# A change to a kernel

A Trainium2 kernel in raw Bass. Each change is traced through the code before it is run; then its result is given, and at the end why.

## The inputs

From the reference program:

~~~python
D_MODEL = 1024
BATCH = 1
SEQ = 1024
DEPTH = 1
DEC_BATCH = 8
DEC_SEQ = 4
PAST_LEN = 512
PAGE_SIZE = 128
N_HEADS_ATT = 8
HEAD_DIM = 64
D_ATT = N_HEADS_ATT * HEAD_DIM
D_CONV = D_MODEL - D_ATT
CONV_WIDTH = 31
Q_BLOCK = 128
D_IN = 3 * D_ATT + N_HEADS_ATT + 2 * D_CONV
PEER_HEADS = 8
PEER_N_KEYS = 128
PEER_N_EXPERTS = PEER_N_KEYS * PEER_N_KEYS
PEER_QUERY_DIM = 256
PEER_HALF = PEER_QUERY_DIM // 2
PEER_TOPK = 16
PEER_TOKEN_BLOCK = 128
EPS = 1e-6
FORGET_BIAS_INIT = 3.0
kernel_name = 'hymba_fox_conformer_peer_adaln_step'
~~~

The reference program's inputs, by name, type and shape:

~~~text
x_prompt: float32 [1, 1024, 1024]
x_sample: float32 [8, 4, 1024]
c_prompt: float32 [1, 1024]
c_sample: float32 [8, 1024]
cache_k: float32 [1, 40, 128, 8, 64]
cache_v: float32 [1, 40, 128, 8, 64]
cache_logf: float32 [1, 40, 128, 8]
state_conv: float32 [1, 8, 30, 512]
page_table: int32 [8, 4]
norm1_g: float32 [1, 1024]
norm2_g: float32 [1, 1024]
w_ada: float32 [1, 1024, 6144]
b_ada: float32 [1, 6144]
w_in: float32 [1, 1024, 2568]
b_f: float32 [1, 8]
b_glu: float32 [1, 1024]
q_norm_g: float32 [1, 64]
k_norm_g: float32 [1, 64]
conv_w: float32 [1, 31, 512]
conv_b: float32 [1, 512]
conv_ln_g: float32 [1, 512]
conv_ln_b: float32 [1, 512]
w_o: float32 [1, 1024, 1024]
peer_w_query: float32 [1, 1024, 2048]
peer_sub_keys: float32 [1, 8, 2, 128, 128]
peer_u: float32 [1, 16384, 1024]
peer_v: float32 [1, 16384, 1024]
~~~

## The kernel

This version passes the check below. Parts that the changes do not touch are left out, as marked.

~~~python
from contextlib import ExitStack
import concourse.bass as bass
from concourse import mybir
F32 = mybir.dt.float32
BF16 = mybir.dt.bfloat16
I32 = mybir.dt.int32
U32 = mybir.dt.uint32
ALU = mybir.AluOpType
ACT = mybir.ActivationFunctionType
X = mybir.AxisListType.X
P = 128
D = 1024
DC = D // P
SEQ = 1024
NB = SEQ // P
NS = 8
QS = 4
TS = NS * QS
H = 8
HD = 64
DA = H * HD
CC = 4
W = 31
# ... lines 24 to 27 left out
AUG = HD + 2
def rows(t):
    return TS if isinstance(t, int) and t == 0 else P
class Own:
    def __init__(self, eng, sem):
        self.eng, self.sem, self.base, self.n = eng, sem, 0, 0
    def start(self, base):
        self.base, self.n = base, 0
    def step(self, ins):
        ins.then_inc(self.sem, 1)
        self.n += 1
    def settle(self):
        self.eng.wait_ge(self.sem, self.base + self.n)
    def carry(self):
        self.eng.sem_inc(self.carrier, 1)
    def do(self, ins):
        self.step(ins)
        self.settle()
def condition(nc, I, S, K):
    with ExitStack() as ctx:
        sb = lambda n, s, d=F32: ctx.enter_context(nc.sbuf_tensor(n, s, d))
        sem = lambda n: ctx.enter_context(nc.semaphore(n))
# ... lines 50 to 53 left out
        gS, gate, gate_s = sb("gS", [P, 2, DC, TS]), sb("gate", [P, 2, D]), sb("gate_s", [TS, 2, D])
# ... lines 55 to 63 left out
        modT, sgT, ident = K["modT"], K["sgT"], K["ident"]
# ... lines 65 to 146 left out
def project(nc, I, O, S, K):
    with ExitStack() as ctx:
        sb = lambda n, s, d=F32: ctx.enter_context(nc.sbuf_tensor(n, s, d))
        sem = lambda n: ctx.enter_context(nc.semaphore(n))
        w_in = sb("w_in", [P, DC, DIN])
        xb = sb("xb", [P, D])
# ... lines 153 to 163 left out
        qTb = sb("qTb", [P, H, P])
        kTb = sb("kTb", [P, H, P])
        eg = sb("eg", [P, CC, P])
        uT = sb("uT", [P, CC, P])
# ... lines 168 to 175 left out
        w_sem, small_in, x_in = sem("p_w"), sem("p_small"), sem("p_x")
# ... lines 177 to 185 left out
        own_v, own_a, own_p, cst = sem("p_ownv"), sem("p_owna"), sem("p_ownp"), sem("p_cst")
        OV, OA = 17, 1
        OVN, OAN = 4, 1
        ident = K["ident"]
# ... lines 190 to 478 left out
def sampled(nc, I, O, S, K):
    NP = 4
    with ExitStack() as ctx:
        sb = lambda n, s, d=F32: ctx.enter_context(nc.sbuf_tensor(n, s, d))
        sem = lambda n: ctx.enter_context(nc.semaphore(n))
        psum = lambda n: ctx.enter_context(nc.psum_tensor(n, [P, 512], F32))
# ... lines 485 to 492 left out
        qT = sb("s_qT", [P, CC, TS])
# ... lines 494 to 511 left out
        Pm = sb("Pm", [P, 2, 512 + TS])
# ... lines 513 to 521 left out
        small_in, idx_ready, cst, own_v = sem("s_small"), sem("s_idx"), sem("s_cst"), sem("s_own")
        k_in = [sem(f"s_k{i}") for i in range(2)]
# ... lines 524 to 526 left out
        q_ready, s_done, masks_done, m_ready, e_done = sem("s_q"), sem("s_s"), sem("s_mk"), sem("s_m"), sem("s_e")
# ... lines 528 to 530 left out
        ident = K["ident"]
# ... lines 532 to 543 left out
        def _(pool):
# ... lines 545 to 567 left out
            at = lambda n: bass.IndirectOffsetOnAxis(idx[:, n:n + 1], 0)
# ... lines 569 to 577 left out
        def _(act):
# ... lines 579 to 584 left out
            def soft(g):
                act.wait_ge(m_ready, g + 1)
                act.activation(Pm[:, g, 0:512], SG[g][:, :], ACT.Exp, bias=sm[:, g, 2:3], accum_out=sm[:, g, 3:4])
                act.activation(Pm[:, g, 512:], So[:, g, :], ACT.Exp, bias=sm[:, g, 2:3],
                               accum_out=sm[:, g, 4:5]).then_inc(e_done, 1)
# ... lines 590 to 595 left out
        def _(v):
            own = Own(v, own_v)
            v.wait_ge(pt_in, 16)
            v.wait_ge(cst, 8)
            own.do(v.tensor_copy(lanef[:, :], lane[:, :]))
            v.tensor_scalar(idx[:, :], pt[:, :], float(P), lanef[:, 0:1], ALU.mult, ALU.add).then_inc(idx_ready, 1)
# ... lines 602 to 607 left out
            v.wait_ge(cst, 14)
# ... lines 609 to 615 left out
            v.sem_inc(q_ready, 1)
            def keys(n):
# ... lines 618 to 622 left out
                for c in range(0, CC, 2):
                    v.wait_ge(kt_done, CC * n + c + 1)
                    if n >= 2:
                        v.wait_ge(s_done, n - 1)
                    v.tensor_copy(KT[:, n % 2, c, :], T[c % 2][:, :]).then_inc(kt_dve, 1)
            def soft(g):
                v.wait_ge(s_done, 4 * g + 4)
# ... lines 630 to 634 left out
                v.tensor_scalar(sm[:, g, 2:3], sm[:, g, 5:6], -1.0, None, ALU.mult).then_inc(m_ready, 1)
                v.wait_ge(e_done, g + 1)
                own.do(v.tensor_tensor(sm[:, g, 6:7], sm[:, g, 3:4], sm[:, g, 4:5], ALU.add))
                own.do(v.reciprocal(sm[:, g, 7:8], sm[:, g, 6:7]))
            def weigh(g):
# ... lines 640 to 643 left out
                v.sem_inc(pt_ready, 1)
# ... lines 645 to 653 left out
            v.sem_inc(masks_ready, 1)
# ... lines 655 to 665 left out
        def _(pe):
# ... lines 667 to 676 left out
            def score(n):
                g, o = n // 4, slice(32 * (n % 4), 32 * (n % 4) + 32)
                hq = lambda a, m: a[:, m, :, :].rearrange("p h q -> p (h q)")
                pe.wait_ge(k_in[n % 2], 16 * NP * (n // 2 + 1))
# ... lines 681 to 697 left out
                pe.matmul(so, hq(L, n), later32[:, :], start=False, stop=True).then_inc(s_done, 1)
            def values(g):
                pe.wait_ge(e_done, g + 1)
                for j in range(NP):
                    pe.transpose(AT[:, j * P:(j + 1) * P], Pm[:, g, j * P:(j + 1) * P], ident[:, :])
                pe.transpose(SO[0:TS, 0:P], Pm[:, g, 512:], ident[:, :]).then_inc(pt_done, 1)
# ... lines 704 to 725 left out
NK = 128
TOP = 16
SLOTS = H * TOP
RING = 8
DG = 4
NG = SLOTS
NG_S = NG * TS // P
S_CONV = 2 * H
S_X1 = S_CONV + 12
S_ROUTE = S_X1 + 7
# ... lines 736 to 750 stand in the diff
        sem = lambda n: ctx.enter_context(nc.semaphore("t_" + n))
        psum = lambda n, w: ctx.enter_context(nc.psum_tensor(n, [P, w], F32))
        ring = sb("ring", [P, RING, 2 * D])
        w_o = sb("w_o", [P, DC, D])
        wq = [sb(f"wq{i}", [P, DC, 2 * NK]) for i in range(2)]
        subk = sb("subk", [P, H, 2, NK])
        V = sb("V", [P, NB, DA])
        kh = [sb(f"kh{i}", [AUG, SEQ]) for i in range(2)]
        qTb = sb("t_qT", [AUG, H, P])
        gate = [sb(f"gate{i}", [P, D]) for i in range(2)]
        h2n = sb("h2n", [P, D])
        h2c = sb("h2c", [P, D])
        xb = sb("t_xb", [P, D])
        Pm = sb("t_Pm", [P, SEQ])
        PTs = sb("t_PT", [P, SEQ])
        fT = sb("fT", [P, DC, P])
        win = sb("win", [P, CC, P + W - 1])
        yac = sb("yac", [P, CC, P])
        mask = sb("mask", [P, SEQ], BF16)
        cw = sb("cw", [P, CC, W])
        cv = sb("cv", [P, 3, CC])
# ... lines 772 to 778 left out
        idxn = sb("idxn", [P, SLOTS], I32)
        idxc = sb("idxc", [P, SLOTS], I32)
# ... lines 781 to 792 left out
        fold = sb("fold", [P, TS])
        io16 = sb("io16", [P, TOP])
        io16i = sb("io16i", [P, TOP], I32)
        top = sb("top", [P, H, TOP])
        SS, TT, YY = psum("SS", SEQ), psum("TT", SEQ), psum("YY", D)
        V0, M0 = psum("V0", 512), psum("M0", 512)
        once_in, cst, own_v, own_a = sem("once"), sem("cst"), sem("own_v"), sem("own_a")
# ... lines 800 to 810 stand in the diff
        ms_ready, r0_ready, att_ready, yn_ready = sem("ms"), sem("r0"), sem("att"), sem("yn")
        attT_done, ynT_done, attT_ready, z_ready, catc_ready = sem("attT"), sem("ynT"), sem("attTr"), sem("z"), sem("catc")
        wo_done, x1_ready, ss_ready, xs_ready, x1T_done = sem("wo"), sem("x1"), sem("ss"), sem("xs"), sem("x1T")
        fT_ready, h2_done, h2_ready = sem("fTr"), sem("h2d"), sem("h2")
        qd_done, qh_ready, sc_done, sc_ready = sem("qd"), sem("qh"), sem("scd"), sem("scr")
# ... lines 816 to 834 stand in the diff
                n = H * t + h
                if n >= 2:
# ... lines 837 to 926 stand in the diff
            def rsqrt(count, r, src, ln, out):
                act.wait_ge(ms_ready, count)
# ... lines 929 to 940 stand in the diff
                                       accum_out=mx[:, 2, s // 2:s // 2 + 1]).then_inc(e_done, 1)
                    else:
                        act.wait_ge(pt_done, n)
                        act.activation(PTs[:, 0:nk], TT[:, 0:nk], ACT.Copy).then_inc(pts_ready, 1)
                yl = PTs[0:r, 512:1024]
                if s == S_CONV + 1:
                    act.wait_ge(yT_done, t + 1)
                    act.activation(yl, M0[0:r, :], ACT.Identity, accum_out=stt[0:r, 0, 0:1]).then_inc(y_sum, 1)
                if s == S_CONV + 3:
# ... lines 950 to 957 stand in the diff
                    rsqrt(2 * t + 1, r, stt[0:r, 0, 3:4], stt[0:r, 0, 4:5], stt[0:r, 0, 5:6])
                if s == S_CONV + 8:
                    act.wait_ge(ynT_done, t + 1)
                    for c in range(CC):
                        own.step(act.activation(ez[:, c, 0:r], M0[:, c * P:c * P + r], ACT.Identity,
                                                scale=cv[:, 1, c:c + 1], bias=cv[:, 2, c:c + 1]))
                    own.settle()
                    act.activation(yac[:, :, 0:r], ez[:, :, 0:r], ACT.Exp, scale=-1.0).then_inc(z_ready, 1)
                if s == S_X1 + 1:
                    act.wait_ge(x1_ready, t + 1)
# ... lines 968 to 974 stand in the diff
                                           scale=sgT[:, 1, c, 0:1], bias=modT[:, 24 + c, 0:1])
# ... lines 976 to 989 stand in the diff
                    else:
                        act.activation(qh[:, :, :], made, ACT.Copy).then_inc(qh_ready, 1)
# ... lines 992 to 998 stand in the diff
                if s == S_GATE + 1:
                    act.wait_ge(sh_ready, t + 1)
# ... lines 1001 to 1007 stand in the diff
        @block.vector
        def _(v):
            own = Own(v, own_v)
            own.carrier = carrier_v
# ... lines 1012 to 1016 left out
            def taps(ks, r, rows_of, out_of):
                for k in ks:
                    for c in range(CC):
                        if k:
                            v.wait_ge(own.sem, own.base + own.n - CC + 1)
                            own.step(v.scalar_tensor_tensor(out_of(c), rows_of(c, k), cw[:, c, k:k + 1], out_of(c),
                                                            ALU.mult, ALU.add))
                        else:
# ... lines 1025 to 1031 stand in the diff
                    own.do(v.tensor_tensor(o, i, sgT[:, 1, c, 1:M].unsqueeze(2).to_broadcast([P, NS, QS]), ALU.mult))
                    own.do(v.tensor_tensor(o, o, modT[:, 24 + c, 1:M].unsqueeze(2).to_broadcast([P, NS, QS]), ALU.add))
                own.do(v.tensor_copy(fT[:, :, r:P].rearrange("p c (q t) -> p c q t", t=r),
                                     fT[:, :, 0:r].unsqueeze(2).to_broadcast([P, DC, P // r - 1, r])))
                v.sem_inc(fT_ready, 1)
            def choose(t, h):
                v.wait_ge(sc_ready, H * t + h + 1)
# ... lines 1039 to 1047 left out
                v.sem_inc(sc_free, 1)
# ... lines 1049 to 1074 left out
                    own.step(v.tensor_tensor(eq[:, g, :, :], eq[:, g, :, :],
                                             bix[:, g, :].unsqueeze(1).to_broadcast([P, TOP, TOP]), ALU.mult))
                own.settle()
# ... lines 1078 to 1117 stand in the diff
                        own.carry()
                        own.do(v.tensor_tensor_reduce(out=Pm[:, 0:nk], in0=SS[:, 0:nk], in1=mask[:, 0:nk], scale=1.0,
# ... lines 1120 to 1137 stand in the diff
                if s == S_CONV + 2:
                    v.wait_ge(y_sum, t + 1)
                    v.tensor_scalar(a[:, 1:2], a[:, 0:1], -1.0 / DA, None, ALU.mult).then_inc(nmu_ready, 1)
                if s == S_CONV + 4:
                    v.wait_ge(ssq_ready, t + 1)
                    v.tensor_scalar(a[:, 3:4], a[:, 2:3], 1.0 / DA, EPS, ALU.mult, ALU.add).then_inc(ms_ready, 1)
# ... lines 1144 to 1148 left out
                if s == S_CONV + 9:
                    v.wait_ge(z_ready, t + 1)
                    own.do(v.tensor_scalar(yac[:, :, 0:r], yac[:, :, 0:r], 1.0, None, ALU.add))
                    own.do(v.reciprocal(yac[:, :, 0:r], yac[:, :, 0:r]))
                    v.tensor_tensor(fT[:, CC:DC, 0:r], ez[:, :, 0:r], yac[:, :, 0:r], ALU.mult).then_inc(catc_ready, 1)
# ... lines 1154 to 1162 stand in the diff
                    v.wait_ge(ss_ready, t + 1)
                    v.tensor_scalar(a[:, 3:4], a[:, 2:3], 1.0 / D, EPS, ALU.mult, ALU.add).then_inc(ms_ready, 1)
                if s == S_X1 + 4:
# ... lines 1166 to 1172 stand in the diff
                if s == S_GATE:
                    own.do(v.tensor_copy(gs[:, 0, :], top[:, :, 0]))
                    own.do(v.tensor_tensor(top[:, :, :], top[:, :, :],
                                           gs[:, 0, :].unsqueeze(2).to_broadcast([P, H, TOP]), ALU.subtract))
                    v.sem_inc(sh_ready, 1)
                if s == S_GATE + 2:
                    v.wait_ge(eg_ready, t + 1)
                    own.do(v.tensor_reduce(gs[:, 0, :], gn[:, :, :], X, ALU.add))
# ... lines 1181 to 1191 stand in the diff
                else:
                    v.tensor_copy(gc[:, :], flat)
# ... lines 1194 to 1283 stand in the diff
                    for c in range(CC):
                        mm = pe.transpose(M0[:, c * P:c * P + r], Pm[0:r, 512 + c * P:512 + (c + 1) * P], ident[0:r, 0:r])
                    mm.then_inc(ynT_done, 1)
                if s in (S_CONV + 10, S_CONV + 11):
# ... lines 1288 to 1291 left out
                if s == S_X1 + 5:
# ... lines 1293 to 1295 left out
                    mm.then_inc(x1T_done, 1)
                if s == S_ROUTE:
                    pe.wait_ge(fT_ready, t + 1)
                    for c in range(DC):
                        mm = pe.transpose(TT[:, c * P:(c + 1) * P], fT[:, c, :], ident[:, :])
                    mm.then_inc(h2_done, 1)
# ... lines 1302 to 1308 stand in the diff
                    mm.then_inc(sc_done, 1)
                if S_ROUTE <= s < S_ROUTE + H:
# ... lines 1311 to 1316 left out
                    mm.then_inc(qd_done, 1)
            def project_out(g, chunks, r):
                for k in chunks:
                    mm = pe.matmul(TT[0:r, g * 512:(g + 1) * 512], fT[:, k, 0:r], w_o[:, k, g * 512:(g + 1) * 512],
# ... lines 1321 to 1329 stand in the diff
                                   ring[:, k % RING, D + g * 512:D + (g + 1) * 512],
                                   start=(k == 0), stop=(k == groups_of(e) - 1), skip_group_check=True)
                mm.then_inc(v_done, 1)
            def group(e, k):
                if k:
                    sums(e, k - 1)
# ... lines 1336 to 1361 stand in the diff
    with ExitStack() as ctx:
        K = {}
        for name, shape in (("ident", [P, P]), ("tri", [P, P]), ("ones", [P, P]), ("modT", [P, 48, M]),
                            ("sgT", [P, 2, DC, M])):
            K[name] = ctx.enter_context(nc.sbuf_tensor(name, shape, F32))
# ... lines 1367 to 1370 left out
_OUTS = [("y_prompt", (SEQ, D)), ("y_sample", (TS, D)), ("k_prompt", (SEQ, DA)), ("v_prompt", (SEQ, DA)),
# ... lines 1372 to 1375 left out
_SCRATCH = {"uT": (P, CC, W - 1 + SEQ), "uTs": (P, CC, TS), "qT": (AUG, H, SEQ), "kT": (AUG, H, SEQ),
            "qTs": (P, CC, TS), "kTs": (P, CC, TS), "attTs": (P, CC, TS), "x1": (NB + 1, P, D),
            "gate": (2, P, D), "gate_s": (2, TS, D)}
def kernel(**inputs):
# ... lines 1380 to 1400 left out
    feed, I = {}, {}
    for n, a in arrays.items():
        feed[f"{n}_dram"] = a = np.ascontiguousarray(a)
        I[n] = nc.dram_tensor(f"{n}_dram", a.shape, mybir.dt.from_np(a.dtype), kind="ExternalInput").ap()
    O = {n: nc.dram_tensor(f"{n}_dram_out", s, F32, kind="ExternalOutput").ap() for n, s in _OUTS}
    S = {n: nc.dram_tensor(f"{n}_scratch", s, F32, kind="Internal").ap() for n, s in _SCRATCH.items()}
    S["mask"] = nc.dram_tensor("mask_scratch", (P, 2 * SEQ - P), BF16, kind="Internal").ap()
# ... lines 1408 to 1410 left out
~~~

## The check

Each version is built for the chip and then run in the instruction-level simulator with its race detector on. The run must end, and the outputs must be finite and agree with the reference within bounds. A version can fail by a data race, a semaphore race, a deadlock, NaN or inf, wrong values, a read of memory that it has not written, or a refusal by the build. The simulator fills memory that was never written with NaN and refuses most reads of bytes that still belong to an earlier tile.

## Change 1, to the kernel above

~~~diff
--- before.py
+++ after.py
@@ -736,15 +736,16 @@
 S_GATE = S_ROUTE + H + 2
 STEPS = S_GATE + 3
 PLAN = [3] * 14 + [4] * 2 + [2, 1, 1, 1, 2, 2, 1, 1, 2, 2, 2, 2] + [2, 1, 1, 1, 1, 2, 2] + [2, 2] + [5] * 7 + [6] + [2, 2, 0]
-PLAN_S = [1] * 32 + [0] * (STEPS - 32)
 LOWEST = -3.0e38
-ONCE = 16 * 11
+ONCE = 16 * 8
 OA = 6
-OV0, OVT = 359, 341
-def before(e):
-    return 0 if isinstance(e, int) and e == 0 else NG * (e - 1) + NG_S
+OVT = 341
+def some(n):
+    return not isinstance(n, int) or n > 0
+def height(t):
+    return TS if isinstance(t, int) and t == NB else P
 def groups_of(e):
-    return NG_S if isinstance(e, int) and e == 0 else NG
+    return NG_S if isinstance(e, int) and e == NB else NG
 def tail(nc, I, O, S, K):
     with ExitStack() as ctx:
         sb = lambda n, s, d=F32: ctx.enter_context(nc.sbuf_tensor(n, s, d))
@@ -800,11 +801,11 @@
         g_in = [sem(f"g{i}") for i in range(RING)]
         quarter_copied = sem("quarter")
         idx_copied, dot_done, gelu_done, diag_done, v_done = (sem("idxc"), sem("dot"), sem("gelu"), sem("diag"), sem("v"))
-        carrier_v, carrier, ue_free, yg_done = sem("carrier_v"), sem("carrier"), sem("ue_free"), sem("yg")
+        carrier_v, carrier, yg_done = sem("carrier_v"), sem("carrier"), sem("yg")
         q_in, win_in, mask_in, x_in = sem("q_in"), sem("win_in"), sem("mask_in"), sem("x_in")
         k_in = [sem(f"k{i}") for i in range(2)]
         wq_in = [sem(f"wq{i}") for i in range(2)]
-        gate_in = [sem(f"gate{i}") for i in range(2)]
+        smp_in, gate_in = sem("smp"), sem("gate")
         x1_out, x1_in, y_out, m_out = sem("x1_out"), sem("x1_in"), sem("y_out"), sem("m_out")
         s_done, m_ready, e_done, pt_done, pts_ready, pv_done = (sem("s"), sem("m"), sem("e"), sem("pt"), sem("pts"), sem("pv"))
         conv_done, yT_done, y_sum, nmu_ready, ssq_ready = sem("conv"), sem("yT"), sem("ysum"), sem("nmu"), sem("ssq")
@@ -816,19 +817,17 @@
         idx_ready, sh_ready, eg_ready, route_ready, cur_ready = sem("idx"), sem("shr"), sem("eg"), sem("route"), sem("cur")
         sc_free, y_ready, st_in, stT_done, ue_ready = sem("scf"), sem("y"), sem("st_in"), sem("stT"), sem("ue")
         ident = K["ident"]
-        state = ring[0:120, 0, 0:2 * DA].rearrange("p (g c) -> p g c", g=2)
-        ue = ring[:, 1, 0:CC * NS * (W - 1 + QS)].rearrange("p (c n w) -> p c n w", c=CC, n=NS)
+        state = V[0:120, 0:2, :]
+        ue = V[:, 2:, :].rearrange("p b n -> p (b n)")[:, 0:CC * NS * (W - 1 + QS)]\
+            .rearrange("p (c n w) -> p c n w", c=CC, n=NS)
         modT, sgT = K["modT"], K["sgT"]
         block = ctx.enter_context(nc.Block())
         @block.sync
         def _(sp):
-            loads = ((w_o[:, :, :], I["w_o"].rearrange("(k p) n -> p k n", p=P)),
-                     (subk[:, :, :, :], I["subkT"]), (cw[:, :, :], I["conv_wT"]), (cv[:, :, :], I["conv_v"]),
-                     (fT[:, 0:CC, 0:TS], S["attTs"]), (ue[:, :, :, W - 1:], S["uTs"].rearrange("p c (n q) -> p c n q", n=NS)),
-                     (state, I["state_conv"].rearrange("n w c -> (n w) c").rearrange("(g p) c -> p g c", g=2)),
-                     (xb[0:TS, :], I["x_sample"]), (gate[0][0:TS, :], S["gate_s"][0]), (gate[1][0:TS, :], S["gate_s"][1]),
-                     (V[:, :, :], O["v_prompt"].rearrange("(b p) n -> p b n", p=P)))
-            for dst, src in loads[4:] + loads[:4]:
+            for dst, src in ((V[:, :, :], O["v_prompt"].rearrange("(b p) n -> p b n", p=P)),
+                             (cw[:, :, :], I["conv_wT"]), (cv[:, :, :], I["conv_v"]), (xb[:, :], I["x_prompt"][0:P, :]),
+                             (gate[0][:, :], S["gate"][0]), (gate[1][:, :], S["gate"][1]),
+                             (w_o[:, :, :], I["w_o"].rearrange("(k p) n -> p k n", p=P)), (subk[:, :, :, :], I["subkT"])):
                 sp.dma_start(dst, src).then_inc(once_in, 16)
             wqv = I["w_query"].rearrange("(k p) n -> p k n", p=P)
             def load_wq(t, h):
@@ -837,90 +836,99 @@
                     sp.wait_ge(qd_done, n - 1)
                 sp.dma_start(wq[n % 2][:, :, :], wqv[:, :, h * 2 * NK:(h + 1) * 2 * NK]).then_inc(wq_in[n % 2], 16)
             def load_k(t, h):
-                n, nk = H * (t - 1) + h, keys_of(t)
+                n, nk = H * t + h, keys_of(t)
                 if n >= 2:
                     sp.wait_ge(s_done, n - 1)
                 sp.dma_start(kh[n % 2][:, 0:nk], S["kT"][:, h, 0:nk]).then_inc(k_in[n % 2], 16)
             def prefetch(t):
-                b, nk = t - 1, keys_of(t)
-                if t >= 2:
-                    sp.wait_ge(s_done, H * (t - 1))
-                    sp.wait_ge(m_ready, H * (t - 1))
+                nk = keys_of(t)
+                if t:
+                    sp.wait_ge(s_done, H * t)
+                    sp.wait_ge(m_ready, H * t)
                     sp.wait_ge(conv_done, t)
-                sp.dma_start(qTb[:, :, :], S["qT"][:, :, b * P:(b + 1) * P]).then_inc(q_in, 16)
-                sp.dma_start(mask[:, 0:nk], S["mask"][:, SEQ - P - b * P:SEQ - P - b * P + nk]).then_inc(mask_in, 16)
-                sp.dma_start(win[:, :, :], S["uT"][:, :, b * P:b * P + P + W - 1]).then_inc(win_in, 16)
+                sp.dma_start(qTb[:, :, :], S["qT"][:, :, t * P:(t + 1) * P]).then_inc(q_in, 16)
+                sp.dma_start(mask[:, 0:nk], S["mask"][:, SEQ - P - t * P:SEQ - P - t * P + nk]).then_inc(mask_in, 16)
+                sp.dma_start(win[:, :, :], S["uT"][:, :, t * P:t * P + P + W - 1]).then_inc(win_in, 16)
                 load_k(t, 0)
                 load_k(t, 1)
+            def load_sampled():
+                sp.wait_ge(pv_done, H * NB)
+                sp.dma_start(state, I["state_conv"].rearrange("n w c -> (n w) c").rearrange("(g p) c -> p g c", g=2))\
+                    .then_inc(smp_in, 16)
+                sp.dma_start(ue[:, :, :, W - 1:], S["uTs"].rearrange("p c (n q) -> p c n q", n=NS)).then_inc(smp_in, 16)
+                sp.wait_ge(qd_done, H * NB)
+                sp.dma_start(fT[:, 0:CC, 0:TS], S["attTs"]).then_inc(smp_in, 16)
+                sp.wait_ge(x1_ready, NB)
+                sp.dma_start(gate[0][0:TS, :], S["gate_s"][0]).then_inc(smp_in, 16)
             def tail_io(t):
-                r = rows(t)
-                for h in range(2, H if t else 0):
-                    load_k(t, h)
+                r = height(t)
+                if t < NB:
+                    for h in range(2, H):
+                        load_k(t, h)
+                else:
+                    load_sampled()
                 if t:
                     sp.wait_ge(xs_ready, t)
                     sp.wait_ge(x1_out, 16 * t)
-                    sp.dma_start(xb[:, :], I["x_prompt"][(t - 1) * P:t * P, :]).then_inc(x_in, 16)
-                if t == 1:
-                    sp.dma_start(gate[0][:, :], S["gate"][0]).then_inc(gate_in[0], 16)
+                    sp.dma_start(xb[0:r, :], I["x_prompt"][t * P:(t + 1) * P, :] if t < NB else I["x_sample"])\
+                        .then_inc(x_in, 16)
                 load_wq(t, 0)
                 load_wq(t, 1)
                 sp.wait_ge(x1_ready, t + 1)
                 sp.dma_start(S["x1"][t, 0:r, :], xb[0:r, :]).then_inc(x1_out, 16)
                 if t:
-                    e = t - 1
                     sp.wait_ge(x1_out, 16 * (t + 1))
-                    sp.dma_start(PTs[0:rows(e), :], S["x1"][e, 0:rows(e), :]).then_inc(x1_in, 16)
+                    sp.dma_start(PTs[:, :], S["x1"][t - 1, :, :]).then_inc(x1_in, 16)
                 for h in range(2, H):
                     load_wq(t, h)
-                if t < NB:
+                if t < NB - 1:
                     prefetch(t + 1)
             def store_y(e):
                 sp.wait_ge(y_ready, e + 1)
-                dst = O["y_sample"] if e == 0 else O["y_prompt"][(e - 1) * P:e * P, :]
-                sp.dma_start(dst, Pm[0:rows(e), :]).then_inc(y_out, 16)
+                dst = O["y_sample"] if e == NB else O["y_prompt"][e * P:(e + 1) * P, :]
+                sp.dma_start(dst, Pm[0:height(e), :]).then_inc(y_out, 16)
+            prefetch(0)
             tail_io(0)
             for i in range(1, NB + 1):
                 tail_io(i)
                 store_y(i - 1)
-                if i == 1:
-                    sp.dma_start(gate[1][:, :], S["gate"][1]).then_inc(gate_in[1], 16)
-            sp.dma_start(PTs[:, :], S["x1"][NB, :, :]).then_inc(x1_in, 16)
+            sp.dma_start(PTs[0:TS, :], S["x1"][NB, 0:TS, :]).then_inc(x1_in, 16)
+            sp.dma_start(gate[1][0:TS, :], S["gate_s"][1]).then_inc(gate_in, 16)
             store_y(NB)
             sp.wait_ge(y_out, 16 * (NB + 1))
         @block.gpsimd
         def _(pool):
             pool.iota(io16i[:, :], [[1, TOP]], base=0, channel_multiplier=0).then_inc(cst, 1)
             def experts(e):
-                sampled_rows = isinstance(e, int)
+                sampled_rows = isinstance(e, int) and e == NB
+                half = SLOTS // 2
                 pool.wait_ge(idx_ready, 8 * e + 8)
-                pool.sem_inc(carrier, 1)
-                half = SLOTS // 2
                 if sampled_rows:
                     for q in range(P // TS):
                         o = slice(q * TS, (q + 1) * TS)
-                        c = pool.tensor_copy(idxc[o, half:half + NG_S], idxn[o, q * NG_S:(q + 1) * NG_S])
-                        c.then_inc(quarter_copied, 1)
+                        if q == 0:
+                            pool.sem_inc(carrier, 1)
+                        pool.tensor_copy(idxc[o, 0:NG_S], idxn[o, q * NG_S:(q + 1) * NG_S]).then_inc(quarter_copied, 1)
                     pool.wait_ge(quarter_copied, P // TS)
-                    pool.sem_inc(idx_copied, 2)
+                else:
+                    pool.sem_inc(carrier, 1)
                 for k in range(groups_of(e)):
                     move = not sampled_rows and k in (0, NG // 2)
                     if move:
                         o = slice(0, half) if k == 0 else slice(half, SLOTS)
                         pool.tensor_copy(idxc[:, o], idxn[:, o]).then_inc(idx_copied, 1)
                         pool.wait_ge(idx_copied, 2 * e + (1 if k == 0 else 2))
-                    full = not sampled_rows or k >= RING
-                    if full:
-                        pool.wait_ge(v_done, before(e) + k - RING + 1)
-                    elif k == 0:
-                        pool.wait_ge(ue_free, 1)
-                    if move or full:
+                    n = NG * e + k
+                    if some(n - RING + 1):
+                        pool.wait_ge(v_done, n - RING + 1)
+                    if move or some(n - RING + 1):
                         pool.sem_inc(carrier, 1)
-                    at = half + k if sampled_rows else k
                     pool.indirect_dma_start(ring[:, k % RING, :], None, I["experts"],
-                                            bass.IndirectOffsetOnAxis(idxc[:, at:at + 1], 0)).then_inc(g_in[k % RING], 16)
+                                            bass.IndirectOffsetOnAxis(idxc[:, k:k + 1], 0)).then_inc(g_in[k % RING], 16)
             experts(0)
-            with pool.Fori(1, NB + 1) as e:
+            with pool.Fori(1, NB) as e:
                 experts(e)
+            experts(NB)
         @block.scalar
         def _(act):
             own = Own(act, own_a)
@@ -929,12 +937,12 @@
                 own.do(act.activation(ln, src, ACT.Ln))
                 act.activation(out, ln, ACT.Exp, scale=-0.5).then_inc(r0_ready, 1)
             def step(s, t, nk):
-                r = rows(t)
-                first = isinstance(t, int) and t == 0
+                r = height(t)
+                smp = r == TS
                 if s == 0:
                     own.start(OA * t)
-                if s < 2 * H and not first:
-                    n = H * (t - 1) + s // 2 + 1
+                if s < 2 * H and not smp:
+                    n = H * t + s // 2 + 1
                     if s % 2 == 0:
                         act.wait_ge(m_ready, n)
                         act.activation(Pm[:, 0:nk], Pm[:, 0:nk], ACT.Exp, bias=mx[:, 1, s // 2:s // 2 + 1],
@@ -950,8 +958,8 @@
                     act.wait_ge(nmu_ready, t + 1)
                     act.activation(PTs[0:r, 0:512], yl, ACT.Square, bias=stt[0:r, 0, 1:2],
                                    accum_out=stt[0:r, 0, 2:3]).then_inc(ssq_ready, 1)
-                    if not first:
-                        act.wait_ge(attT_done, t)
+                    if not smp:
+                        act.wait_ge(attT_done, t + 1)
                         act.activation(fT[:, 0:CC, :], SS[:, 0:512].rearrange("p (c t) -> p c t", c=CC),
                                        ACT.Copy).then_inc(attT_ready, 1)
                 if s == S_CONV + 5:
@@ -968,7 +976,7 @@
                     act.activation(Pm[0:r, :], xb[0:r, :], ACT.Square, accum_out=stt[0:r, 1, 2:3]).then_inc(ss_ready, 1)
                 if s == S_X1 + 3:
                     rsqrt(2 * t + 2, r, stt[0:r, 1, 3:4], stt[0:r, 1, 4:5], stt[0:r, 1, 5:6])
-                if s == S_X1 + 6 and not first:
+                if s == S_X1 + 6 and not smp:
                     act.wait_ge(x1T_done, t + 1)
                     for c in range(DC):
                         a = act.activation(fT[:, c, :], SS[:, c * P:(c + 1) * P], ACT.Identity,
@@ -976,14 +984,14 @@
                     a.then_inc(fT_ready, 1)
                 if s == S_ROUTE + 1:
                     act.wait_ge(h2_done, t + 1)
-                    if not first:
+                    if some(t):
                         act.wait_ge(cur_ready, t)
                     act.activation(h2n[:, :], TT[:, :], ACT.Copy).then_inc(h2_ready, 1)
                 if S_ROUTE <= s < S_ROUTE + H:
                     h = s - S_ROUTE
                     act.wait_ge(qd_done, H * t + h + 1)
                     made = M0[:, 0:2 * P].rearrange("p (g t) -> p g t", g=2)
-                    if first:
+                    if smp:
                         act.activation(qh[:, :, :].rearrange("p g (q t) -> p g q t", t=TS),
                                        made[:, :, 0:TS].unsqueeze(2).to_broadcast([P, 2, P // TS, TS]),
                                        ACT.Copy).then_inc(qh_ready, 1)
@@ -992,7 +1000,7 @@
                 if S_ROUTE + 1 <= s < S_ROUTE + 1 + H:
                     h = s - S_ROUTE - 1
                     act.wait_ge(sc_done, H * t + h + 1)
-                    if not first or h:
+                    if some(t) or h:
                         act.wait_ge(sc_free, H * t + h)
                     act.activation(sc[:, :, :].rearrange("p g k -> p (g k)"), V0[:, 0:2 * NK],
                                    ACT.Copy).then_inc(sc_ready, 1)
@@ -1001,7 +1009,7 @@
                     act.activation(gn[:, :, :], top[:, :, :], ACT.Exp).then_inc(eg_ready, 1)
                     assert own.n == OA, own.n
             def gelu(e, k):
-                act.wait_ge(dot_done, before(e) + k + 1)
+                act.wait_ge(dot_done, NG * e + k + 1)
                 a = k % RING
                 act.activation(ga[:, a:a + 1], act8[:, a:a + 1], ACT.Gelu).then_inc(gelu_done, 1)
             iterate(act, step, gelu, lambda e: None, lambda e: None, prologue=lambda: act.wait_ge(once_in, ONCE))
@@ -1025,7 +1033,7 @@
                             own.step(v.tensor_scalar(out_of(c), rows_of(c, k), cw[:, c, 0:1], cv[:, 0, c:c + 1],
                                                      ALU.mult, ALU.add))
             def modulate(r):
-                v.wait_ge(x1T_done, 1)
+                v.wait_ge(x1T_done, NB + 1)
                 for c in range(DC):
                     o = fT[:, c, 0:r].rearrange("p (n q) -> p n q", n=NS)
                     i = SS[:, c * P:c * P + r].rearrange("p (n q) -> p n q", n=NS)
@@ -1078,40 +1086,36 @@
                 for g in range(2):
                     own.step(v.tensor_reduce(ss[:, g, :], eq[:, g, :, :], X, ALU.add))
                 own.settle()
-                if h == 0 and not (isinstance(t, int) and t == 0):
+                if h == 0 and some(t):
                     v.wait_ge(idx_copied, 2 * t)
                 v.scalar_tensor_tensor(idxn[:, h * TOP:(h + 1) * TOP], ss[:, 0, :], float(NK), ss[:, 1, :],
                                        ALU.mult, ALU.add).then_inc(idx_ready, 1)
             def step(s, t, nk):
-                r = rows(t)
-                first = isinstance(t, int) and t == 0
+                r = height(t)
+                smp = r == TS
                 if s == 0:
-                    own.start(0 if first else OV0 + OVT * (t - 1))
-                    if first:
-                        v.wait_ge(cst, 1)
-                        own.do(v.tensor_copy(io16[:, :], io16i[:, :]))
-                        own.do(v.tensor_reduce(fold[:, :], ident[:, :].rearrange("p (q t) -> p t q", t=TS), X, ALU.add))
-                        v.wait_ge(stT_done, 1)
-                        for g in range(2):
-                            src = (SS, TT)[g][:, 0:CC * 120].rearrange("p (c n w) -> p c n w", c=CC, n=4)
-                            for c in range(CC):
-                                own.step(v.tensor_copy(ue[:, c, 4 * g:4 * g + 4, 0:W - 1], src[:, c, :, :]))
-                        own.settle()
-                        taps(range(W), r, lambda c, k: ue[:, c, :, k:k + QS],
-                             lambda c: yac[:, c, 0:TS].rearrange("p (n q) -> p n q", n=NS))
-                        own.settle()
-                        v.sem_inc(conv_done, 1)
-                        v.sem_inc(ue_free, 1)
-                if s < 2 * H and not first:
+                    own.start(OVT * t)
+                    if some(t - 1):
+                        v.wait_ge(y_out, 16 * (t - 1))
+                if smp and s == 1:
+                    v.wait_ge(stT_done, 1)
+                    for g in range(2):
+                        src = (SS, TT)[g][:, 0:CC * 120].rearrange("p (c n w) -> p c n w", c=CC, n=4)
+                        for c in range(CC):
+                            own.step(v.tensor_copy(ue[:, c, 4 * g:4 * g + 4, 0:W - 1], src[:, c, :, :]))
+                    own.settle()
+                if smp and 2 <= s < S_CONV:
+                    taps(range(W * (s - 2) // (S_CONV - 2), W * (s - 1) // (S_CONV - 2)), r,
+                         lambda c, k: ue[:, c, :, k:k + QS],
+                         lambda c: yac[:, c, 0:TS].rearrange("p (n q) -> p n q", n=NS))
+                if s < 2 * H and not smp:
                     h = s // 2
                     if s == 0:
-                        v.wait_ge(win_in, 16 * t)
+                        v.wait_ge(win_in, 16 * (t + 1))
                     if s % 2 == 0:
-                        n = H * (t - 1) + h + 1
+                        n = H * t + h + 1
                         if s == 0:
-                            v.wait_ge(mask_in, 16 * t)
-                            if not isinstance(t, int) or t > 1:
-                                v.wait_ge(y_out, 16 * (t - 1))
+                            v.wait_ge(mask_in, 16 * (t + 1))
                         else:
                             v.wait_ge(pt_done, n - 1)
                         v.wait_ge(s_done, n)
@@ -1120,18 +1124,18 @@
                                                       scalar=LOWEST, op0=ALU.add, op1=ALU.max,
                                                       accum_out=mx[:, 0, h:h + 1]))
                         v.tensor_scalar(mx[:, 1, h:h + 1], mx[:, 0, h:h + 1], -1.0, None, ALU.mult).then_inc(m_ready, 1)
-                    if s == 0:
+                    if s == 0 and some(t):
                         v.wait_ge(z_ready, t)
                     taps([k for k in (2 * s, 2 * s + 1) if k < W], r, lambda c, k: win[:, c, k:k + P],
                          lambda c: yac[:, c, :])
-                    if s == 2 * H - 1:
-                        own.settle()
-                        v.sem_inc(conv_done, 1)
+                if s == S_CONV - 1:
+                    own.settle()
+                    v.sem_inc(conv_done, 1)
                 a = stt[0:r, 0, :]
-                if s == S_CONV + 1 and not first:
-                    v.wait_ge(e_done, H * t)
+                if s == S_CONV + 1 and not smp:
+                    v.wait_ge(e_done, H * t + H)
                     own.do(v.reciprocal(rl[:, :], mx[:, 2, :]))
-                    v.wait_ge(pv_done, H * t)
+                    v.wait_ge(pv_done, H * t + H)
                     v.tensor_tensor(Pm[:, 0:DA].rearrange("p (h d) -> p h d", h=H),
                                     V0[:, :].rearrange("p (h d) -> p h d", h=H),
                                     rl[:, :].unsqueeze(2).to_broadcast([P, H, HD]), ALU.mult).then_inc(att_ready, 1)
@@ -1154,9 +1158,10 @@
                 a = stt[0:r, 1, :]
                 if s == S_X1:
                     v.wait_ge(wo_done, t + 1)
-                    if not first:
+                    if some(t):
                         v.wait_ge(x_in, 16 * t)
-                        v.wait_ge(gate_in[0], 16)
+                    if smp:
+                        v.wait_ge(smp_in, 64)
                     own.do(v.tensor_tensor(PTs[0:r, :], TT[0:r, :], gate[0][0:r, :], ALU.mult))
                     v.tensor_tensor(xb[0:r, :], xb[0:r, :], PTs[0:r, :], ALU.add).then_inc(x1_ready, 1)
                 if s == S_X1 + 2:
@@ -1166,7 +1171,7 @@
                     v.wait_ge(r0_ready, 2 * t + 2)
                     newton(a[:, 3:4], a[:, 5:6], a[:, 6:7], a[:, 7:8], a[:, 4:5])
                     v.tensor_scalar(Pm[0:r, :], xb[0:r, :], a[:, 4:5], None, ALU.mult).then_inc(xs_ready, 1)
-                if s == S_X1 + 6 and first:
+                if s == S_X1 + 6 and smp:
                     modulate(r)
                 if S_ROUTE + 2 <= s < S_ROUTE + 2 + H:
                     choose(t, s - S_ROUTE - 2)
@@ -1181,11 +1186,11 @@
                     own.do(v.reciprocal(gs[:, 1, :], gs[:, 0, :]))
                     own.do(v.tensor_tensor(gn[:, :, :], gn[:, :, :],
                                            gs[:, 1, :].unsqueeze(2).to_broadcast([P, H, TOP]), ALU.mult))
-                    assert own.n == (OV0 if first else OVT), own.n
+                    assert smp or own.n == OVT, own.n
             def begin(e):
                 v.wait_ge(h2_ready, e + 1)
                 flat = gn[:, :, :].rearrange("p h k -> p (h k)")
-                if isinstance(e, int) and e == 0:
+                if isinstance(e, int) and e == NB:
                     for q in range(P // TS):
                         o = slice(q * TS, (q + 1) * TS)
                         v.tensor_copy(gc[o, 0:NG_S], flat[o, q * NG_S:(q + 1) * NG_S])
@@ -1194,90 +1199,100 @@
                 v.tensor_copy(h2c[:, :], h2n[:, :]).then_inc(cur_ready, 1)
                 v.wait_ge(cur_ready, e + 1)
             def diag(e, k):
-                n = before(e) + k
-                folded = isinstance(e, int) and e == 0
+                n = NG * e + k
+                folded = isinstance(e, int) and e == NB
                 v.wait_ge(gelu_done, n + 1)
-                if not folded or k >= DG:
+                if some(n - DG + 1):
                     v.wait_ge(v_done, n - DG + 1)
                 v.tensor_scalar(dg[:, k % DG, 0:TS] if folded else dg[:, k % DG, :], fold[:, :] if folded else ident[:, :],
                                 ga[:, k % RING:k % RING + 1], gc[:, k:k + 1], ALU.mult, ALU.mult).then_inc(diag_done, 1)
             def group(e, k):
                 u = ring[:, k % RING, 0:D]
-                v.wait_ge(g_in[k % RING], 16 * ((before(e) + k - k % RING) // RING + 1) if isinstance(e, int)
-                          else 16 * (NG // RING * (e - 1) + (NG_S + k) // RING + 1))
+                v.wait_ge(g_in[k % RING], 16 * (NG // RING * e + k // RING + 1))
                 v.tensor_tensor_reduce(out=u, in0=u, in1=h2c[:, :], scale=1.0, scalar=0.0, op0=ALU.mult,
                                        op1=ALU.add, accum_out=act8[:, k % RING:k % RING + 1]).then_inc(dot_done, 1)
                 if k:
                     diag(e, k - 1)
             def end(e):
-                r = rows(e)
+                r = height(e)
                 diag(e, groups_of(e) - 1)
-                v.wait_ge(v_done, before(e) + groups_of(e))
+                v.wait_ge(v_done, NG * e + groups_of(e))
                 v.wait_ge(x1_in, 16 * (e + 1))
-                if not isinstance(e, int) or e > 0:
-                    v.wait_ge(gate_in[1], 16)
+                if r == TS:
+                    v.wait_ge(gate_in, 16)
                 v.tensor_tensor(Pm[0:r, :], YY[0:r, :], gate[1][0:r, :], ALU.mult).then_inc(yg_done, 1)
                 v.wait_ge(yg_done, e + 1)
                 v.tensor_tensor(Pm[0:r, :], Pm[0:r, :], PTs[0:r, :], ALU.add).then_inc(y_ready, 1)
-            iterate(v, step, group, begin, end, prologue=lambda: v.wait_ge(once_in, ONCE))
+            def prologue():
+                v.wait_ge(once_in, ONCE)
+                v.wait_ge(cst, 1)
+                v.tensor_copy(io16[:, :], io16i[:, :]).then_inc(cst, 1)
+                v.tensor_reduce(fold[:, :], ident[:, :].rearrange("p (q t) -> p t q", t=TS), X, ALU.add).then_inc(cst, 1)
+                v.wait_ge(cst, 3)
+            iterate(v, step, group, begin, end, prologue)
         @block.tensor
         def _(pe):
             def weigh(h, t, nk):
-                n = H * (t - 1) + h + 1
+                n = H * t + h + 1
                 pe.wait_ge(pts_ready, n)
                 for b in range(nk // P):
                     mm = pe.matmul(V0[:, h * HD:(h + 1) * HD], PTs[:, b * P:(b + 1) * P], V[:, b, h * HD:(h + 1) * HD],
                                    start=(b == 0), stop=(b == nk // P - 1))
                 mm.then_inc(pv_done, 1)
             def step(s, t, nk):
-                r = rows(t)
-                first = isinstance(t, int) and t == 0
-                if s == 0 and first:
+                r = height(t)
+                smp = r == TS
+                if s == 0 and smp:
+                    pe.wait_ge(smp_in, 64)
+                    pe.wait_ge(fT_ready, t)
+                    pe.wait_ge(h2_ready, t)
                     for g in range(2):
                         for c in range(CC):
                             mm = pe.transpose((SS, TT)[g][:, c * 120:(c + 1) * 120], state[:, g, c * P:(c + 1) * P],
                                               ident[0:120, 0:120])
                     mm.then_inc(stT_done, 1)
-                if s < 2 * H and not first:
+                if s < 2 * H and not smp:
                     h = s // 2
-                    n = H * (t - 1) + h + 1
+                    n = H * t + h + 1
                     if s % 2 == 0:
                         if h:
                             weigh(h - 1, t, nk)
                             pe.wait_ge(m_ready, n - 1)
                         else:
-                            pe.wait_ge(q_in, 16 * t)
-                            pe.wait_ge(fT_ready, t)
-                            pe.wait_ge(sc_ready, H * t)
-                        pe.wait_ge(k_in[h % 2], 64 * (t - 1) + 16 * (h // 2 + 1))
-                        for b in range(nk // 512):
-                            mm = pe.matmul(SS[:, b * 512:(b + 1) * 512], qTb[:, h, :], kh[h % 2][:, b * 512:(b + 1) * 512],
+                            pe.wait_ge(q_in, 16 * (t + 1))
+                            if some(t):
+                                pe.wait_ge(fT_ready, t)
+                                pe.wait_ge(sc_ready, H * t)
+                        pe.wait_ge(k_in[h % 2], 64 * t + 16 * (h // 2 + 1))
+                        for b in range(0, nk, 512):
+                            o = slice(b, min(b + 512, nk))
+                            mm = pe.matmul(SS[:, o], qTb[:, h, :], kh[h % 2][:, o],
                                            start=True, stop=True)
                         mm.then_inc(s_done, 1)
                     else:
                         pe.wait_ge(e_done, n)
-                        if h == 0:
+                        if h == 0 and some(t):
                             pe.wait_ge(h2_ready, t)
                         for b in range(nk // P):
                             mm = pe.transpose(TT[:, b * P:(b + 1) * P], Pm[:, b * P:(b + 1) * P], ident[:, :])
                         mm.then_inc(pt_done, 1)
                 if s == S_CONV:
-                    if not first:
+                    if not smp:
                         weigh(H - 1, t, nk)
                     pe.wait_ge(conv_done, t + 1)
-                    if not first:
+                    if some(t):
                         pe.wait_ge(qh_ready, H * t)
                     for c in range(CC):
                         mm = pe.transpose(M0[0:r, c * P:(c + 1) * P], yac[:, c, 0:r], ident[:, :])
                     mm.then_inc(yT_done, 1)
-                if s == S_CONV + 2 and not first:
-                    pe.wait_ge(att_ready, t)
+                if s == S_CONV + 2 and not smp:
+                    pe.wait_ge(att_ready, t + 1)
                     for c in range(CC):
                         mm = pe.transpose(SS[:, c * P:(c + 1) * P], Pm[:, c * P:(c + 1) * P], ident[:, :])
                     mm.then_inc(attT_done, 1)
                 if s in (S_CONV + 4, S_CONV + 5):
-                    if not first:
-                        pe.wait_ge(attT_ready, t)
+                    if not smp:
+                        pe.wait_ge(attT_ready, t + 1)
                     project_out(s - S_CONV - 4, range(CC), r)
                 if s == S_CONV + 7:
                     pe.wait_ge(yn_ready, t + 1)
@@ -1302,7 +1317,7 @@
                 if S_ROUTE + 1 <= s < S_ROUTE + 1 + H:
                     h = s - S_ROUTE - 1
                     pe.wait_ge(qh_ready, H * t + h + 1)
-                    if not first or h:
+                    if some(t) or h:
                         pe.wait_ge(sc_ready, H * t + h)
                     for g in range(2):
                         mm = pe.matmul(V0[:, g * NK:(g + 1) * NK], qh[:, g, :], subk[:, h, g, :], start=True, stop=True)
@@ -1321,9 +1336,9 @@
                                    start=(k == 0), stop=(k == DC - 1), skip_group_check=True)
                 return mm
             def sums(e, k):
-                w = rows(e)
-                pe.wait_ge(diag_done, before(e) + k + 1)
-                if k == 0 and (not isinstance(e, int) or e > 0):
+                w = height(e)
+                pe.wait_ge(diag_done, NG * e + k + 1)
+                if k == 0 and some(e):
                     pe.wait_ge(y_ready, e)
                 for g in range(2):
                     mm = pe.matmul(YY[0:w, g * 512:(g + 1) * 512], dg[:, k % DG, 0:w],
@@ -1336,26 +1351,27 @@
             iterate(pe, step, group, lambda e: None, lambda e: sums(e, groups_of(e) - 1),
                     prologue=lambda: pe.wait_ge(once_in, ONCE))
 def keys_of(t):
-    return SEQ // 2 if t <= NB // 2 else SEQ
+    return P if t == 0 else SEQ // 2 if t < NB // 2 else SEQ
 def iterate(eng, step, group, begin, end, prologue):
-    def both(t, nk, plan):
+    def both(t, nk):
         begin(t - 1)
         for s in range(STEPS):
             step(s, t, nk)
-            for k in range(sum(plan[:s]), sum(plan[:s + 1])):
+            for k in range(sum(PLAN[:s]), sum(PLAN[:s + 1])):
                 group(t - 1, k)
         end(t - 1)
-    assert sum(PLAN) == NG and sum(PLAN_S) == NG_S and len(PLAN) == len(PLAN_S) == STEPS
+    assert sum(PLAN) == NG and len(PLAN) == STEPS
     prologue()
     for s in range(STEPS):
-        step(s, 0, 0)
-    both(1, SEQ // 2, PLAN_S)
-    with eng.Fori(2, NB // 2 + 1) as t:
-        both(t, SEQ // 2, PLAN)
-    with eng.Fori(NB // 2 + 1, NB + 1) as t:
-        both(t, SEQ, PLAN)
+        step(s, 0, keys_of(0))
+    both(1, keys_of(1))
+    with eng.Fori(2, NB // 2) as t:
+        both(t, SEQ // 2)
+    with eng.Fori(NB // 2, NB) as t:
+        both(t, SEQ)
+    both(NB, 0)
     begin(NB)
-    for k in range(NG):
+    for k in range(NG_S):
         group(NB, k)
     end(NB)
 def build(nc, I, O, S):
~~~

### Trace

1. The diff, in order.
   - Constants: `PLAN_S`, `OV0` and `before` go; `ONCE` becomes 16*8; `some` and `height` are new; the sampled tile moves from t=0 to t=NB=8.
   - Semaphores: `ue_free` and the `gate_in` pair go; `smp_in` and a single `gate_in` come.
   - Views: `state` and `ue` move from `ring` to `V`.
   - sync: one-time loads, `prefetch`, `load_sampled`, `tail_io`, `store_y`.
   - gpsimd: `experts` and the `idxc` columns.
   - scalar, vector, tensor: thresholds shifted by one tile; sampled convolution spread over steps 1 to 15; constants set up in the vector prologue.
   - `keys_of` and `iterate`: new tile order.

2. One-time loads. The tuple holds V, cw, cv, xb, gate[0], gate[1], w_o and subk, which is 8 DMAs, so `once_in` reaches 128 = ONCE. Each engine seen using these waits for the full count.

3. Tile order. Tile 0 has nk=128, tile 1 has 512, `Fori(2, 4)` 512, `Fori(4, 8)` 1024, and `both(NB, 0)` is the sampled tile. Sync's `keys_of` gives 128 at 0, 512 at 1 to 3 and 1024 at 4 to 7, so loads and compute agree. At nk=128 the score loop runs once with `slice(0, 128)`, and `weigh` and the transposes run one block. Nothing reads `kh` or `mask` beyond column 128 there.

4. Attention loads. `prefetch(0)` precedes `tail_io(0)`; `tail_io(t)` prefetches t+1 for t up to 6. `q_in`, `mask_in` and `win_in` reach 16(t+1), as waited. Each `k_in` semaphore gets four loads per tile; the wait `64 * t + 16 * (h // 2 + 1)` gives 16 at t=0,h=0, 208 at t=3,h=1 and 512 at t=7,h=7. `load_k` waits `s_done` n-1, so the previous use of that buffer has ended and one load per semaphore is in flight.

5. Is V free when the sampled data land? `sp.wait_ge(pv_done, H * NB)` is 64, the last weighted sum of tile 7. `state` takes blocks 0 and 1; `ue` needs 4*8*34=1088 of the 3072 elements in blocks 2 to 7. They do not overlap. fT is loaded after `qd_done` 64; the h2 transposes that also read fT come earlier on TensorE. gate[0] is loaded after `x1_ready` 8, whose instruction follows the settled gate multiply.

6. Is everything there before use? Four DMAs raise `smp_in` to 64, and TensorE waits for 64 at s=0, so partial completions cannot satisfy it. It then waits `fT_ready` 8 and `h2_ready` 8, which release SS and TT from ScalarE's reads. VectorE waits `stT_done` 1 before it touches `ue`, so it inherits `smp_in`. The gate read waits for 64 itself.

7. Sampled convolution. The eight copies settle at s=1. For s=2 the taps are 0 and 1; s=8 gives 31*6//14=13 to 31*7//14=15, taps 13 and 14; s=15 ends at 31. All 31 taps run once. With k=1,c=0 the wait is base+12-4+1=base+9, the first tap's write for chunk 0. At s=15 a settle precedes the `conv_done` increment. Could dropping the `z_ready` wait race on `yac`? VectorE already waited `z_ready` 8 in tile 7 at S_CONV+9, so ScalarE's last write is ordered.

8. Own counters. The prologue does not use `own_v`, so tile 0 starts at base 0, and each prompt tile contributes 341 by the assertion. Tile 8 starts at 2728 and has no successor. ScalarE's sampled count is 4+2=6=OA. In the prologue only iota can satisfy `cst` 1; VectorE adds two increments after that wait and waits for 3.

9. Expert ring. Prompt tiles use 128 gathers, 16 per slot. At n=7 no release wait is needed; n=8 waits `v_done` 1; n=1024 waits 1017, exactly the previous slot-0 user 1016. The vector wait for e=8,k=0 is 16*(128+1)=2064, the 129th gather in slot 0. k=31 waits 16*132. Diagonal n=4 waits `v_done` 1, and n=1024 waits 1021. The plan sums to 128 over 48 steps; the final loop has 32 groups.

10. Sampled indices. `idx_ready` 72 marks all of tile 8. `idxc[o, 0:NG_S]` overwrites columns 0 to 31; their gathers in e=7 ended, since k=127 waited `v_done` 1016. `quarter_copied` 4 covers all quarters before gathering. Tile 8's `choose` needs `idx_copied` 16, which e=0..7 supply at two each. The second copy of e=7 needs `v_done` 953, 57 groups into that tile, and 83 groups precede this choose in the plan. No cycle appears.

11. PSUM. M0 at S_CONV waits `qh_ready` 64. V0 waits `sc_ready` 64. TT for projection follows `conv_done` 9, after VectorE read the state transposes. Column sums in YY wait `y_ready` 8. Tile 0 skips only waits with no predecessor. `modulate` waits `x1T_done` 9, this tile's increment.

12. Outputs. `y_out` 16*(t-1) is waited from t=2 through t=8, including the sampled tile, before Pm is reused. PTs for x1[8] and gate[1] load after `y_ready` 8, so end(7) has read both.

13. Does end(8) overwrite Pm while store 7 reads it? VectorE waits `x1_in` 144 and `gate_in` 16, never `y_out` 128. The Trainium skill's DMA page says completions are not FIFO per issuing engine, so these waits do not strictly prove it. The sequence of store, x1 load and final end, with no `y_out` wait, was already there with the same neighbours. The check accepted that structure; the change only shortens the interval from 128 groups to 32, each still a gather plus compute. The residual risk is small.

14. Sync for deadlock. `tail_io(8)` starts after `y_ready` 7, the end of both(7); all three waits in `load_sampled` are met by then. Before `S_ROUTE`, TensorE at tile 8 waits for only those loads, and sync then waits `xs_ready` 8 and `x1_ready` 9 in natural order. The left-out query lines keep their text; the verdict does not rest on them.

15. No certain fault was found. The riskiest new access is `state`/`ue` landing in V, closed by `sp.wait_ge(pv_done, H * NB)` and `pe.wait_ge(smp_in, 64)`. Step 13 leaves a small race possibility. The forecast is a pass.

Verdict before the run: it passes the check (chance of passing: 82 in 100).

### Result

The version failed with a data race.

~~~text
RaceCondition: Serialization hazard (Pool instruction with Q7 core 2 reading SBUF partitions 32-47 then Pool instruction with Q7 core 0 reading SBUF partitions 32-47): the earlier instruction completes at semaphore $187 >= 2048 and engine Pool has only waited for $187 >= 2032 when the current instruction issues; two Q7 cores both reading, or both writing, the same 16 SBUF partitions at the same time can corrupt data and hang the Pool engine (seen on trn2 hardware). Make the Pool engine wait for the earlier instruction's completion before it issues the current one.
Earlier instruction:
I-4483 :  PL DMACopy out=[dt.float32@ring_set+10240:[[16384, 128], [1, 2048]]] in=[dt.float32@experts_dram_set:[[2048, 16384], [1, 2048]], dt.int32@idxc_set+125:[[128, 128], [1, 1]], R[Pool_last_index_4481]] queue=qPoolDynamic mode=Copy oob_is_err=True cce_op=AluOpType.bypass single_packet=False ant_dge_precooked=False  update:S[t_g5]+=16
Current instruction:
I-4503 :  PL TensorCopy out=[dt.int32@idxc_set+4096:[[128, 32], [1, 32]]] in=[dt.int32@idxn_set+4128:[[128, 32], [1, 32]]]  update:S[t_quarter]++1
~~~

## Trying a fix

The message names gather k=125 of e=7 (`idxc` column 125, semaphore `t_g5`) and the quarter copy q=1 of `experts(NB)`, which starts at partition 32. The gather has core 2 on partitions 32-47; the copy has core 0 there. That gather is n=1021, the 128th on slot 5, so it completes at 16*128=2048. Pool's last wait before the copies that concerns the ring, `v_done` 1016 at k=127, covers slot 5 only through n=1013, count 2032. `idx_ready` 72 proves no more. The sampled tile once came first with no gather before it; `experts(NB)` after the prompt tiles set this off. The copies need every earlier gather complete. Waiting on all eight `g_in` before q=0 covers q=1 to 3; full-height copies keep core and partitions matched.

~~~diff
--- before.py
+++ after.py
@@ -905,4 +905,6 @@
                 pool.wait_ge(idx_ready, 8 * e + 8)
                 if sampled_rows:
+                    for i in range(RING):
+                        pool.wait_ge(g_in[i], 16 * NB * NG // RING)
                     for q in range(P // TS):
                         o = slice(q * TS, (q + 1) * TS)
~~~

Each slot receives 8*16 prompt gathers, so all eight counts are exactly 2048 and Pool has already issued them; the waits need nothing from tile NB's gathers and cannot form a cycle. Later increments are issued by Pool after the waits. The waits stand before the existing `carrier` increment. The main risk is a second fault later in the run that this one hid, for instance the final write of `Pm` beside store 7, or a left-out line tied to the old order. Chance of passing: 80 in 100.

The patched version passed the check.

The pass confirms that Pool's waits for count 2048 on all eight `g_in` clear the hazard; the patched version was not run on a chip. The patch cures the fault, since every prompt gather is complete before a copy starts at partition 32, 64 or 96. It gives up overlap between the last gathers and the q=0 copy, whose cores match theirs. The prompt-first order stays.

## Why change 1 failed

In a Pool compute instruction the cores are counted from the operand's start partition. Two cores may not both read, or both write, the same 16 partitions at once, even where columns and tensors differ. The message states that hazard and asks that Pool wait for the gather's completion before it issues the copy. The hazard is real on trn2: a chip could corrupt data or hang. The old kernel ran these copies at e=0, ahead of the block's first gather, which `quarter_copied` held back until they were done.

The trace in hindsight. Step 10 went wrong. It said of columns 0 to 31 that "their gathers in e=7 ended, since k=127 waited `v_done` 1016". That is true of those columns and settles the overwrite, but it treats overlapping bytes as the only Pool hazard. The same number shows that gathers k=121 to 127 were not known complete. Step 10 never compared the Pool neighbours on either side of the moved copies.

Step 13 found that no printed wait for `y_out` 128 precedes end(8)'s write to Pm, which is true. It was wrong to add that the waits there "do not strictly prove it", and it leaned instead on the earlier structure and on timing, which orders nothing. The wait for `x1_in` 144 does order the write, through the ring. Within one ring a later packet's write comes after an earlier packet's read, and sync issues store 7 before the x1 load that raises `x1_in` to 144. With 128 and 32 rows, both spread over all 16 engines by the rule on the Trainium skill's DMA page. The patched version keeps those lines and passed. Step 10 also miscounts the second index copy of e=7. At k=64 that copy stands before the wait for `v_done` 953, so the last such wait ahead of it is the one for 952 at k=63, 56 groups into the tile. The 83 groups before the choose still suffice, so its finding of no cycle stands.

To carry over. When a change brings together Pool instructions whose operands start at different partitions, in either order, work out which core serves each 16-partition group. Where different cores both read, or both write, the same group, check that Pool has waited for the earlier instruction to complete, even where the bytes differ.
